# A change to a kernel

A Trainium2 kernel in Tile. Each change is traced through the code before it is run; then its result is given, and at the end why.

## The inputs

From the reference program:

~~~python
D_MODEL = 1024
BATCH = 1
SEQ = 512
DEPTH = 1
D_MIX = D_MODEL
D_LRU = D_MIX // 2
D_ATTN = D_MIX - D_LRU
LRU_BLOCKS = 8
LRU_BLOCK_W = D_LRU // LRU_BLOCKS
CONV_W = 4
LRU_C = 8.0
N_HEADS = 8
HEAD_DIM = D_ATTN // N_HEADS
MOBA_BLOCK = 256
MOBA_TOPK = 3
Q_CHUNK = 16
EPS = 1e-6
D_IN = 2 * D_LRU + 4 * D_ATTN
kernel_name = "hymba_rglru_moba_adaln_layer"
_drawn_inputs = setup_inputs
def setup_inputs(seed: int = 0) -> dict:
    key = jax.random.key(seed)
    ks = jax.random.split(key, 16)
    f32 = jnp.float32
    x = jax.random.normal(ks[0], (BATCH, SEQ, D_MODEL), f32)
    c = jax.random.normal(ks[1], (BATCH, D_MODEL), f32)
    w_ada = jax.random.normal(ks[2], (DEPTH, D_MODEL, 3 * D_MODEL), f32) * D_MODEL ** -0.5
    b_ada = jax.random.normal(ks[3], (DEPTH, 3 * D_MODEL), f32) * 0.01
    norm_g = 1.0 + 0.02 * jax.random.normal(ks[4], (DEPTH, D_MODEL), f32)
    w_in = jax.random.normal(ks[5], (DEPTH, D_MODEL, D_IN), f32) * D_MODEL ** -0.5
    conv_w = jax.random.normal(ks[6], (DEPTH, CONV_W, D_LRU), f32) * CONV_W ** -0.5
    conv_b = jax.random.normal(ks[7], (DEPTH, D_LRU), f32) * 0.01
    lru_wa = jax.random.normal(ks[8], (DEPTH, LRU_BLOCKS, LRU_BLOCK_W, LRU_BLOCK_W), f32) * LRU_BLOCK_W ** -0.5
    lru_ba = jax.random.normal(ks[9], (DEPTH, D_LRU), f32) * 0.01
    lru_wi = jax.random.normal(ks[10], (DEPTH, LRU_BLOCKS, LRU_BLOCK_W, LRU_BLOCK_W), f32) * LRU_BLOCK_W ** -0.5
    lru_bi = jax.random.normal(ks[11], (DEPTH, D_LRU), f32) * 0.01
    a0 = jax.random.uniform(ks[12], (DEPTH, D_LRU), f32, minval=0.9, maxval=0.999)
    lru_lambda = jnp.log(a0) - jnp.log1p(-a0)
    q_norm_g = 1.0 + 0.02 * jax.random.normal(ks[13], (DEPTH, HEAD_DIM), f32)
    k_norm_g = 1.0 + 0.02 * jax.random.normal(ks[14], (DEPTH, HEAD_DIM), f32)
    w_out = jax.random.normal(ks[15], (DEPTH, D_MIX, D_MODEL), f32) * D_MIX ** -0.5
    return {"x": x, "c": c, "w_ada": w_ada, "b_ada": b_ada, "norm_g": norm_g, "w_in": w_in,
            "conv_w": conv_w, "conv_b": conv_b, "lru_wa": lru_wa, "lru_ba": lru_ba,
            "lru_wi": lru_wi, "lru_bi": lru_bi, "lru_lambda": lru_lambda,
            "q_norm_g": q_norm_g, "k_norm_g": k_norm_g, "w_out": w_out}
def setup_inputs(seed=0):
    import zlib
    import numpy as np
    out = dict(_drawn_inputs(seed))
    spreads = {}
    factors = {'b_ada': 4.207,
     'norm_g': 5.327,
     'conv_b': 19.75,
     'lru_ba': 64.0,
     'lru_bi': 60.21,
     'q_norm_g': 8.0,
     'k_norm_g': 8.0}
    for name, (base, spread) in spreads.items():
        noise = np.random.default_rng([zlib.crc32(name.encode()), seed]).standard_normal(out[name].shape)
        drawn = base * np.exp(spread * noise) if base else spread * noise
        out[name] = __import__('jax').numpy.asarray(drawn.astype(out[name].dtype))
    for name, factor in factors.items():
        out[name] = (out[name] * factor).astype(out[name].dtype)
    return out
~~~

## The kernel

This version passes the check below.

~~~python
from collections import deque
from contextlib import ExitStack
import concourse.bass as bass
import concourse.tile as tile
from concourse import mybir
from concourse.masks import make_identity
from concourse._compat import with_exitstack
F32 = mybir.dt.float32
F32R = mybir.dt.float32r
BF16 = mybir.dt.bfloat16
AF = mybir.ActivationFunctionType
ALU = mybir.AluOpType
AX = mybir.AxisListType
MULT, ADD, SUB, MAX = ALU.mult, ALU.add, ALU.subtract, ALU.max
P = 128
S = 512
D = 1024
KT = D // P
NT = S // P
NH = 8
EPS = 1e-6
NEG = -3.0e38
C_C, C_BSH, C_BSC, C_NG, C_CW, C_CB, C_BA, C_LAM, C_GQ, C_GK = 0, 8, 16, 24, 32, 48, 52, 60, 64, 65
NCOL = 66
NSLOT = 71
RESERVE = 10
SAME, SWITCH = 0.13, 0.1
EPS_PICK, ALPHA = 0.2, 0.1
NSTAGE = 3
NC1 = 896
T0, TK, LEAD, NWARM, WSTEP = 15.5, 5.2, 4.0, 18, 0.35
class Buf:
    def __init__(self, name, kind, dt=F32, n=512, bank=None, t=None):
        self.name, self.kind, self.dt, self.n, self.bank, self.t = name, kind, dt, n, bank, t
        self.ops, self.state, self.prev, self.left, self.unit = [], {}, None, 0, None
    def f(self):
        return self.t.bitcast(F32)
class Op:
    def __init__(self, i, fn, costs, out_lat):
        self.i, self.fn, self.costs, self.out_lat = i, fn, costs, out_lat
        self.preds, self.succs, self.bufs = set(), [], []
        self.dl, self.start, self.fin, self.eng = None, None, None, None
class Plan:
    LAT = {"PE": 0.25, "ACT": 0.22, "DVE": 0.2, "POOL": 0.22, "DMA": 2.1}
    def __init__(self, pe_t0, window, dma_window, bias):
        self.bias = bias
        self.ops, self.pe_t, self.banks, self.wides = [], pe_t0, {}, {}
        self.window, self.dma_window = window, dma_window
    def slot(self, name, dt=F32, n=512):
        return Buf(name, "slot", dt, n)
    def bank(self, name, i):
        b = Buf(name, "bank", bank=i)
        b.prev = self.banks.get(i)
        self.banks[i] = b
        return b
    def wide(self, name, i, shape, dt=F32):
        b = Buf(name, "wide", dt, shape)
        b.unit, b.prev = i, self.wides.get(i)
        self.wides[i] = b
        return b
    def op(self, fn, costs, reads=(), writes=(), out_lat=None, dl=None, rel=0.0, window=None, sbuf=None, bulk=False, bias=None, mode="full"):
        o = Op(len(self.ops), fn, costs, out_lat)
        o.mode = mode
        o.bulk, o.bias = bulk, self.bias if bias is None else bias
        o.est, o.sbuf, o.free = rel, True, window
        for lst, wr in ((reads, False), (writes, True)):
            for x in lst:
                b, key = x if isinstance(x, tuple) else (x, None)
                if b.prev is not None and not b.ops:
                    o.preds.update(b.prev.ops)
                for k2, (ws, rs) in b.state.items():
                    if key is None or k2 is None or key == k2:
                        o.preds.update(ws)
                        if wr:
                            o.preds.update(rs)
                if wr:
                    if key is None:
                        b.state = {}
                    b.state[key] = ([o], [])
                else:
                    b.state.setdefault(key, ([], []))[1].append(o)
                if not b.ops or b.ops[-1] is not o:
                    b.ops.append(o)
                o.bufs.append(b)
                if b.kind == "bank":
                    o.sbuf = False
        if sbuf is not None:
            o.sbuf = sbuf
        o.preds.discard(o)
        for p in o.preds:
            p.succs.append(o)
        o.own = "PE" in costs and dl is None
        if "PE" in costs:
            o.dl = o.want = self.pe_t
            self.pe_t += costs["PE"]
        if dl is not None:
            o.dl = dl
        self.ops.append(o)
        return o
    @staticmethod
    def locks(o, e):
        return e == "POOL" or (e == "DVE" and o.sbuf)
    def schedule(self):
        for o in reversed(self.ops):
            c = min(o.costs.values())
            lat = max(self.LAT[e] for e in o.costs)
            best = [s.dl - (0 if "PE" in o.costs and "PE" in s.costs else lat) - c for s in o.succs]
            if o.dl is not None:
                best.append(o.dl)
            o.dl = min(best)
        for o in self.ops:
            seen = []
            for b in o.bufs:
                if b not in seen:
                    seen.append(b)
                    b.left += 1
            o.bufs = seen
            o.np = len(o.preds)
        free = {"slot": [(0.0, i) for i in range(NSLOT)], "stage": [(0.0, i) for i in range(NSTAGE)]}
        eng = {"PE": 0.0, "ACT": 0.0, "DVE": 0.0, "POOL": 0.0, "DMA": 1.0}
        ready = [o for o in self.ops if o.np == 0]
        order, port, late, mode = [], 0.0, 0.0, "full"
        while ready:
            best = None
            for o in ready:
                st = o.est
                ok = True
                need = {}
                for b in o.bufs:
                    if b.kind in free and b.unit is None:
                        need[b.kind] = need.get(b.kind, 0) + 1
                if (need and "PE" not in o.costs) or "DMA" in o.costs:
                    wide = o.free if o.free is not None else self.dma_window if "DMA" in o.costs else self.window
                    st = max(st, o.dl + late - wide)
                for kind, n in need.items():
                    if kind == "slot" and o.bulk and len(free[kind]) < n + RESERVE:
                        ok = False
                        break
                    if len(free[kind]) < n:
                        ok = False
                        break
                    st = max(st, sorted(free[kind])[n - 1][0])
                if not ok:
                    continue
                e, s = min(((e, max(st, eng[e], port if self.locks(o, e) else 0.0)) for e in o.costs),
                           key=lambda es: es[1] + o.costs[es[0]] + o.bias.get(es[0], 0.0))
                if e == "PE" and o.mode != mode:
                    s += SWITCH
                o.cand = (e, s)
                if best is None or s < best[0]:
                    best = (s, o)
            if best is None:
                raise RuntimeError("no buffer left: " + str([[b.name for b in o.bufs] for o in ready][:5]))
            s0, o0 = best
            e0 = o0.cand[0]
            o = min((r for r in ready if getattr(r, "cand", None) and r.cand[0] == e0 and r.cand[1] <= s0 + EPS_PICK),
                    key=lambda r: r.cand[1] + ALPHA * r.dl)
            for r in ready:
                if r is not o:
                    r.cand = None
            e, s = o.cand
            o.eng, o.start, o.fin = e, s, s + o.costs[e]
            eng[e] = o.fin
            if self.locks(o, e):
                port = o.fin
            if e == "PE":
                mode = o.mode
            if e == "PE" and o.own:
                late = max(0.0, s - o.want)
            for b in o.bufs:
                if b.kind in free and b.unit is None:
                    free[b.kind].sort()
                    b.unit = free[b.kind].pop(0)[1]
            for b in o.bufs:
                b.left -= 1
                if b.left == 0 and b.kind in free:
                    free[b.kind].append((max(x.fin for x in b.ops) + 0.1, b.unit))
            ready.remove(o)
            order.append(o)
            for q in o.succs:
                q.np -= 1
                q.est = max(q.est, o.fin + (0 if e == "PE" and "PE" in q.costs else SAME if e in q.costs
                                            else self.LAT[e] + (0.08 if "PE" in q.costs else 0.0)))
                if q.np == 0:
                    ready.append(q)
        order.sort(key=lambda o: (o.start, o.i))
        return order
def c_act(n, ap=0, ps=False):
    return (0.052 if ps else 0.095) + n / 1200 + 0.093 * ap
def c_dve(n, ap=0, ps=False, fast=False):
    return 0.07 + (n / 2 if fast else n) / 960 + 0.065 * ap
def c_tt(n):
    return {"DVE": c_dve(n), "POOL": 0.13 + 0.00225 * n}
def c_mm(n, k=1):
    return k * (0.0133 + n / 2400)
@with_exitstack
def hybrid_layer_kernel(ctx: ExitStack, tc, x, small, bgate, wbd, wad, w1, wp, out):
    nc = tc.nc
    act, dve, pool, pe, sp = nc.scalar, nc.vector, nc.gpsimd, nc.tensor, nc.sync
    ctx.enter_context(tc.manual_schedule())
    cp = ctx.enter_context(tc.tile_pool(name="cp", bufs=1))
    ps = ctx.enter_context(tc.tile_pool(name="ps", bufs=1, space=bass.MemoryType.PSUM))
    pl = Plan(13.0, 26.0, 40.0, {"DVE": 0.5})
    op, slot, bank, wide = pl.op, pl.slot, pl.bank, pl.wide
    def fixed(name, shape, dt=F32):
        return Buf(name, "fixed", t=cp.tile(shape, dt, name=name))
    def copy(dst, d_ap, src, s_ap, n, psum=False, scale=None, reads=(), bulk=False, bias=None):
        ap = 0 if scale is None else 1
        def fn(e):
            if e is act:
                act.activation(d_ap(), s_ap(), AF.Copy, scale=1.0 if scale is None else scale())
            elif scale is None:
                dve.tensor_copy(d_ap(), s_ap())
            else:
                dve.tensor_scalar(d_ap(), s_ap(), scale(), None, op0=MULT)
        return op(fn, {"ACT": c_act(n, ap, psum), "DVE": c_dve(n, ap, psum, not psum)}, [src, *reads], [dst],
                  bulk=bulk, bias=bias)
    def tt(dst, d_ap, a, a_ap, b, b_ap, n, alu, psum=False, dve_only=False):
        def fn(e):
            e.tensor_tensor(d_ap(), a_ap(), b_ap(), op=alu)
        costs = {"DVE": c_dve(n)} if psum or dve_only else c_tt(n)
        return op(fn, costs, [a, b], [dst])
    def split(src, s_ap, n, name, bulk=False, dve_only=False):
        h, l = slot(name + "h", F32R, n), slot(name + "l", F32R, n)
        copy(h, lambda: h.t[:, :n], src, s_ap, n, bulk=bulk)
        tt(l, lambda: l.t[:, :n], src, s_ap, h, lambda: h.f()[:, :n], n, SUB,
           dve_only=dve_only)
        return h, l
    def dma(fn, mb, writes, extra=0.0, **kw):
        ndma[0] += 1
        if ndma[0] < 45 and "dl" not in kw:
            kw["dl"] = 0.001 * ndma[0]
        return op(lambda e: fn(), {"DMA": 0.05 + mb * 2.55 + extra}, [], writes, out_lat=2.0, **kw)
    ndma = [0]
    sm = fixed("sm", [P, NCOL])
    dma(lambda: sp.dma_start(sm.t, small), 0.06, [sm])
    xw = [wide(f"x{i}", i, (2, D)) for i in range(2)]
    for t in range(NT):
        dma(lambda t=t: sp.dma_start(xw[t // 2].t[:, t % 2, :], x[t * P:(t + 1) * P, :]), 0.5, [(xw[t // 2], t)],
            1.0 if t == 2 else 0.1)
    ident, ones = fixed("ident", [P, P]), fixed("ones", [P, P])
    maskf = fixed("maskf", [P, 512])
    warm, nhalf = fixed("warm", [P, 128], BF16), fixed("nhalf", [P, 8])
    op(lambda e: make_identity(nc, ident.t), {"POOL": 0.6}, [], [ident])
    op(lambda e: dve.memset(ones.t, 1.0), {"DVE": 0.1}, [], [ones])
    onesr = fixed("onesr", [P, P], F32R)
    op(lambda e: dve.tensor_copy(onesr.t, ones.t), {"DVE": 0.15}, [ones], [onesr])
    op(lambda e: dve.memset(warm.t, 0.0), {"DVE": 0.1}, [], [warm])
    op(lambda e: dve.memset(nhalf.t, -0.5), {"DVE": 0.1}, [], [nhalf])
    def mk_mask(e):
        pool.memset(maskf.t, 0.0)
        pool.affine_select(maskf.t[:, 384:], maskf.t[:, 384:], pattern=[[-1, P]], compare_op=ALU.is_ge, fill=NEG,
                           base=0, channel_multiplier=1)
    op(mk_mask, {"POOL": 0.8}, [], [maskf])
    def col(base, i=0, n=1):
        return sm.t[:, base + i:base + i + n]
    cs, hb, gqk = fixed("cs", [P, 8]), fixed("hb", [P, 8]), fixed("gqk", [P, 1])
    gm, ga_ = fixed("gm", [P, 8, 2]), fixed("gad", [P, 8, 2])
    op(lambda e: act.activation(cs.t, col(C_C, 0, 8), AF.Tanh, scale=0.5), {"ACT": 0.2}, [sm], [cs])
    def mk_cs(e):
        dve.scalar_tensor_tensor(cs.t, cs.t, 1.0, col(C_C, 0, 8), op0=ADD, op1=MULT)
        dve.tensor_scalar(cs.t, cs.t, 0.5, None, op0=MULT)
    op(mk_cs, {"DVE": 0.2}, [sm], [cs])
    csz = fixed("csz", [P, 8, 32])
    op(lambda e: pool.memset(csz.t, 0.0), {"POOL": 0.3}, [], [csz])
    op(lambda e: dve.tensor_copy(csz.t[:, :, 0:1], cs.t.unsqueeze(2)), {"DVE": 0.1}, [cs], [csz], sbuf=False)
    def mk_gm(e):
        dve.memset(gm.t[:, :, 0:1], 1.0)
        dve.tensor_copy(gm.t[:, :, 1:2], col(C_NG, 0, 8).unsqueeze(2))
        dve.tensor_copy(ga_.t[:, :, 0:1], col(C_BSH, 0, 8).unsqueeze(2))
        dve.scalar_tensor_tensor(ga_.t[:, :, 1:2], col(C_BSC, 0, 8).unsqueeze(2), 1.0, gm.t[:, :, 1:2], op0=ADD,
                                 op1=MULT)
    op(mk_gm, {"DVE": 0.4}, [sm], [gm, ga_], sbuf=False)
    op(lambda e: dve.tensor_scalar(hb.t, col(C_BA, 0, 8), 0.5, None, op0=MULT), {"DVE": 0.1}, [sm], [hb], sbuf=False)
    op(lambda e: dve.scalar_tensor_tensor(gqk.t, col(C_GQ), 0.125, col(C_GK), op0=MULT, op1=MULT),
       {"DVE": 0.1}, [sm], [gqk], sbuf=False)
    nl, ex, den, z, z2, po = (fixed(n_, [P, 4]) for n_ in ("nl", "ex", "den", "zz", "z2", "po"))
    sp4, sn4 = fixed("sp4", [P, 4]), fixed("sn4", [P, 4])
    lam = col(C_LAM, 0, 4)
    def sp_a(e):
        dve.tensor_scalar(nl.t, lam, -1.0, None, op0=MULT)
        dve.tensor_tensor(ex.t, lam, nl.t, op=MAX)
    op(sp_a, {"DVE": 0.2}, [sm], [nl, ex], sbuf=False)
    op(lambda e: act.activation(ex.t, ex.t, AF.Exp, scale=-1.0), {"ACT": 0.2}, [], [ex])
    def tiny(fn, reads, writes, n=1, rel=0.0):
        op(lambda e: fn(), {"DVE": 0.13 * n}, reads, writes, sbuf=False, rel=rel)
    tiny(lambda: dve.tensor_scalar(den.t, ex.t, 2.0, None, op0=ADD), [ex], [den])
    tiny(lambda: dve.reciprocal(den.t, den.t), [], [den])
    tiny(lambda: dve.tensor_tensor(z.t, ex.t, den.t, op=MULT), [ex, den], [z])
    tiny(lambda: dve.tensor_tensor(z2.t, z.t, z.t, op=MULT), [z], [z2])
    tiny(lambda: dve.tensor_scalar(po.t, z2.t, 2.0 / 17.0, None, op0=MULT), [z2], [po])
    for d in (15, 13, 11, 9, 7, 5, 3):
        tiny(lambda d=d: dve.scalar_tensor_tensor(po.t, po.t, 2.0 / d, z2.t, op0=ADD, op1=MULT), [z2], [po])
    tiny(lambda: dve.scalar_tensor_tensor(po.t, po.t, 2.0, z.t, op0=ADD, op1=MULT), [z], [po])
    tiny(lambda: dve.tensor_scalar(nl.t, nl.t, 0.0, None, op0=MAX), [], [nl])
    tiny(lambda: dve.tensor_tensor(sp4.t, po.t, nl.t, op=ADD), [po, nl], [sp4])
    tiny(lambda: dve.tensor_scalar(sn4.t, sp4.t, -4.0, None, op0=MULT), [sp4], [sn4])
    tiny(lambda: dve.tensor_scalar(sp4.t, sp4.t, 4.0, None, op0=MULT), [], [sp4])
    xs = [wide(f"xs{i}", 2 + i, (4, S)) for i in range(2)]
    x_ring = deque([0, 1, 2, 6, 7])
    EDL = 9.0
    for t in range(NT):
        w = xw[t // 2]
        ss, r, nh = fixed(f"ss{t}", [P, 2]), fixed(f"r{t}", [P, 1]), 1 if t < 2 else 2
        for i in range(nh):
            def sq(e, t=t, w=w, ss=ss, i=i, n=D // nh):
                junk = xs[1].t.rearrange("p k s -> p (k s)")[:, (t % 2) * D + i * n:(t % 2) * D + (i + 1) * n]
                src = w.t[:, t % 2, i * n:(i + 1) * n]
                if e is act:
                    act.activation(junk, src, AF.Square, accum_out=ss.t[:, i:i + 1])
                else:
                    dve.scalar_tensor_tensor(junk, src, 1.0, src, op0=MULT, op1=MULT, accum_out=ss.t[:, i:i + 1])
            op(sq, {"ACT": c_act(D // nh, 1) + 0.1 * nh, "DVE": c_dve(D // nh) + 0.15}, [(w, t)],
               [(xs[1], ("j", t % 2, i)), (ss, i)], bias={})
        def ms(e, ss=ss, r=r, nh=nh):
            if nh == 2:
                dve.tensor_tensor(r.t, ss.t[:, 0:1], ss.t[:, 1:2], op=ADD)
            dve.tensor_scalar(r.t, r.t if nh == 2 else ss.t[:, 0:1], 1.0 / D, EPS, op0=MULT, op1=ADD)
        op(ms, {"DVE": 0.1 * nh}, [ss], [r], sbuf=False)
        op(lambda e, r=r: pool.tensor_tensor(r.t, r.t, nhalf.t[:, 0:1], op=ALU.pow), {"POOL": 0.5}, [nhalf], [r])
        def xr_(e, t=t, w=w, r=r):
            v = w.t[:, t % 2, :]
            dve.tensor_scalar(v, v, r.t, None, op0=MULT)
        op(xr_, {"DVE": c_dve(D, 1, fast=True)}, [r], [(w, t)])
    def x_tr(t, i):
        x_ring.rotate(-1)
        b, w = bank(f"xT{t}{i}", x_ring[-1]), xw[t // 2]
        def fn(e):
            for k in range(4):
                c0 = (4 * i + k) * P
                pe.transpose(b.t[:, k * P:(k + 1) * P], w.t[:, t % 2, c0:c0 + P], ident.t)
        op(fn, {"PE": 0.45}, [(w, t), ident], [b], dl=EDL + t + 7.0 * i)
        src = lambda: b.t.rearrange("p (k s) -> p k s", k=4)
        dst = lambda: xs[i].t[:, :, t * P:(t + 1) * P]
        copy((xs[i], t), dst, b, src, 512, psum=True, reads=[(xs[i], ("j", u, h)) for u in (0, 1) for h in (0, 1)] if i else [],
             bias={})
    NA, NB = 512, NC1 - 512
    warm_ps2 = bank("warm2", 5)
    T_ = [T0 + TK * i for i in range(KT)]
    GROUPS, PEADA = ((0,), (1,), (2,), (3, 4), (5, 6), (7,)), (4, 1, 0)
    for i in range(NWARM):
        op(lambda e: [pe.matmul(warm_ps2.t[:, :P], warm.t, warm.t, start=True, stop=True) for _ in range(4)],
           {"PE": 0.4}, [warm], [warm_ps2], dl=40.0, rel=1.0 + WSTEP * i)
    pl.pe_t = 11.0
    misc = bank("misc", 3)
    acc1 = []
    gs = fixed("gs", [P, 8, 2])
    hh, hl, ada, W1 = [None] * KT, [None] * KT, {}, {}
    def load_ada(i):
        ks = GROUPS[i]
        n = len(ks)
        nd = KT // n
        acc = slot(f"ada{i}", n=256 * n)
        part = bank(f"adap{i}", PEADA[i]) if i < len(PEADA) else None
        for r in range(n):
            st = Buf(f"st{i}{r}", "stage")
            for q in range(2):
                dma(lambda st=st, q=q, r=r: sp.dma_start(st.t[:, q * 1024:(q + 1) * 1024],
                                                         wad[ks[0] + r, :, q * 1024:(q + 1) * 1024]), 0.5, [(st, q)],
                    (0.1, 0.3, 0.1)[i] if i < 3 else 0.0)
            if part is not None:
                for q in range(2):
                    def mm(e, q=q, st=st):
                        for j in range(4):
                            d = 4 * q + j
                            pe.matmul(part.t[32 * j:32 * j + 32, :256], csz.t[:, d, :],
                                      st.t[:, d * 256:(d + 1) * 256], start=q == 0, stop=q == 1,
                                      tile_position=(0, 32 * j))
                    op(mm, {"PE": 0.55}, [(st, q), csz], [part], dl=T_[ks[0]] - 5 + q, mode="col32")
                op(lambda e: act.activation(acc.t[:, :256], part.t[:, :256], AF.Copy), {"ACT": c_act(256, 0, True)},
                   [part], [acc], dl=T_[ks[0]] - 3.5)
                continue
            for j in range(nd):
                def stt(e, st=st, j=j, d=nd * r + j):
                    w, c_ = st.t[:, j * 256 * n:(j + 1) * 256 * n], cs.t[:, d:d + 1]
                    if d == 0:
                        dve.tensor_scalar(acc.t[:, :256 * n], w, c_, None, op0=MULT)
                    else:
                        dve.scalar_tensor_tensor(acc.t[:, :256 * n], w, c_, acc.t[:, :256 * n], op0=MULT, op1=ADD)
                op(stt, {"DVE": c_dve(256 * n, 1, fast=r + j == 0)}, [(st, j * 2 // nd), cs], [acc])
        for q, k in enumerate(ks):
            ada[k] = (acc, 256 * q)
    def load_w(k):
        a, b = slot(f"wa{k}"), slot(f"wb{k}", n=NB)
        dma(lambda: sp.dma_start(a.t, w1[k, :, :512]), 0.25, [a])
        dma(lambda: sp.dma_start(b.t[:, :NB], w1[k, :, 512:]), 0.25 * NB / 512, [b])
        W1[k] = (split(a, lambda: a.t, 512, f"wA{k}", dve_only=k < 2),
                 split(b, lambda: b.t[:, :NB], NB, f"wB{k}", dve_only=k < 2))
    def gs_make(k, n):
        def mm(e):
            for k2 in range(k, k + n):
                acc, c0 = ada[k2]
                for o in (0, 1):
                    pe.matmul(misc.t[:, 2 * k2 + o:2 * k2 + o + 1], acc.t[:, c0 + o * P:c0 + (o + 1) * P],
                              ones.t[:, 0:1], start=True, stop=True)
        op(mm, {"PE": 0.43 * n}, [ada[k][0], ones], [(misc, k)], dl=T_[k] - LEAD)
        g = gs.t[:, k:k + n, :]
        def mk(e):
            m = misc.t[:, 2 * k:2 * (k + n)].rearrange("p (k o) -> p k o", o=2)
            dve.tensor_tensor(g, m, gm.t[:, k:k + n, :], op=MULT)
            dve.tensor_tensor(g, g, ga_.t[:, k:k + n, :], op=ADD)
        op(mk, {"DVE": 0.25}, [(misc, k), gm, ga_], [(gs, k)], sbuf=False)
    def h_make(k):
        src = lambda: xs[k // 4].t[:, k % 4, :]
        key = next(ks[0] for ks in GROUPS if k in ks)
        sh, g = gs.t[:, k, 0:1], gs.t[:, k, 1:2]
        hf = slot(f"hf{k}")
        xkeys = [(xs[k // 4], t) for t in range(NT)]
        def mk_h(dst, e):
            if e is act:
                act.activation(dst.t, src(), AF.Identity, bias=sh, scale=g)
            else:
                dve.tensor_scalar(dst.t, src(), g, sh, op0=MULT, op1=ADD)
        op(lambda e: mk_h(hf, e), {"ACT": c_act(512, 2)}, [*xkeys, (gs, key)], [hf])
        hh[k], hl[k] = slot(f"h{k}h", F32R), slot(f"h{k}l", F32R)
        if k < 2:
            op(lambda e: mk_h(hh[k], e), {"DVE": c_dve(512, 2, fast=True)}, [*xkeys, (gs, key)], [hh[k]])
        else:
            op(lambda e: act.activation(hh[k].t, hf.t, AF.Copy) if e is act else dve.tensor_copy(hh[k].t, hf.t),
               {"ACT": c_act(512), "DVE": c_dve(512, fast=True)}, [hf], [hh[k]])
        tt(hl[k], lambda: hl[k].t, hf, lambda: hf.t, hh[k], lambda: hh[k].f(), 512, SUB, dve_only=k < 2)
    def mm1(k, j, terms):
        g, c0 = (0, j * P) if j < 4 else (1, (j - 4) * P)
        acc, (wh, wl) = acc1[j], W1[k][g]
        todo = [((wh, hh[k]), (wl, hh[k]), (wh, hl[k]))[i] for i in terms]
        def fn(e):
            for i, (a, b) in zip(terms, todo):
                pe.matmul(acc.t, a.t[:, c0:c0 + P], b.t, start=k == 0 and i == 0, stop=k == KT - 1 and i == 2)
        op(fn, {"PE": c_mm(512, len(terms))}, [*{t for ab in todo for t in ab}], [acc])
    load_ada(0)
    load_w(0)
    for t in range(NT):
        for i in range(2):
            x_tr(t, i)
    load_ada(1)
    gs_make(0, 1)
    h_make(0)
    load_w(1)
    load_ada(2)
    acc1 += [bank(f"xl{j}", 4 + j) for j in range(4)] + [bank(f"gl{j}", j) for j in range(NC1 // P - 4)]
    gs_make(1, 1)
    h_make(1)
    load_w(2)
    load_ada(3)
    for k in range(KT):
        pl.pe_t = T_[k]
        if k + 3 < KT:
            load_w(k + 3)
        if k in (1, 3):
            load_ada((k + 7) // 2)
        nj = len(acc1)
        for i, (j, terms) in enumerate([(j, (0, 1)) for j in range(nj)] + [(j, (2,)) for j in range(nj)]):
            mm1(k, j, terms)
            if i == 1 and k + 2 < KT:
                ks = next(g for g in GROUPS if k + 2 in g)
                if k + 2 == ks[0]:
                    gs_make(k + 2, len(ks))
                h_make(k + 2)
    xl_ps, gl_ps = acc1[:4], acc1[4:]
    def w_piece(i, n=4):
        st = Buf(f"wp{i}", "stage")
        dma(lambda: sp.dma_start(st.t[:, :n * 512], wp[i, :, :n * 512]), 0.25 * n, [st])
        return [split(st, lambda j=j: st.t[:, j * 512:(j + 1) * 512], 512, f"w{i}_{j}", True) for j in range(n)]
    gacc, gbc = [], []
    GW = 60.0
    def gate_acc():
        for hf in range(2):
            g = slot(f"ga{hf}")
            op(lambda e, g=g: pool.memset(g.t, 0.0), {"POOL": 0.5}, [], [g], window=GW)
            dma(lambda g=g, hf=hf: sp.dma_start(g.t[0:1, :], bgate[:, hf * 512:(hf + 1) * 512]), 0.01, [g], window=GW)
            gacc.append(g)
        for i in range(4):
            st = Buf(f"wg{i}", "stage")
            dma(lambda st=st, i=i: sp.dma_start(st.t, wp[4 + i]), 1.0, [st], window=GW)
            for dd in range(2):
                for hf in range(2):
                    def stt(e, st=st, dd=dd, hf=hf, d=2 * i + dd):
                        w = st.t[:, dd * 1024 + hf * 512:dd * 1024 + (hf + 1) * 512]
                        dve.scalar_tensor_tensor(gacc[hf].t, w, cs.t[:, d:d + 1], gacc[hf].t, op0=MULT, op1=ADD)
                    op(stt, {"DVE": c_dve(512, 1)}, [st, cs], [gacc[hf]])
    def gate_bc(b_):
        for hf in range(2):
            b = bank(f"gb{hf}", b_[hf])
            g_h, g_l = split(gacc[hf], lambda hf=hf: gacc[hf].t, 512, f"gas{hf}")
            def mm(e, b=b, g_h=g_h, g_l=g_l):
                pe.matmul(b.t, onesr.t, g_h.t, start=True, stop=False)
                pe.matmul(b.t, onesr.t, g_l.t, start=False, stop=True)
            op(mm, {"PE": c_mm(512, 2)}, [onesr, g_h, g_l], [b])
            g = slot(f"gbc{hf}")
            copy(g, lambda g=g: g.t, b, lambda b=b: b.t, 512, psum=True)
            gbc.append(g)
    def z_half(accs, wk, natural, first, hooks=()):
        for a, acc in enumerate(accs):
            for j in range(4):
                kt = (0 if first else 4) + j
                wh, wl = wk[j]
                def fn(e, a=a, acc=acc, j=j, kt=kt, wh=wh, wl=wl):
                    for p, (hx, wx) in enumerate(((hh, wh), (hl, wh), (hh, wl))):
                        s0, s1 = first and j == 0 and p == 0, (not first) and j == 3 and p == 2
                        if natural:
                            pe.matmul(acc.t, hx[kt].t[:, a * P:(a + 1) * P], wx.t, start=s0, stop=s1)
                        else:
                            pe.matmul(acc.t, wx.t[:, a * P:(a + 1) * P], hx[kt].t, start=s0, stop=s1)
                op(fn, {"PE": c_mm(512, 3)}, [hh[kt], hl[kt], wh, wl], [acc])
            if a < len(hooks) and hooks[a] is not None:
                hooks[a]()
    wb_ = slot("wbd")
    dma(lambda: sp.dma_start(wb_.t, wbd), 0.25, [wb_], dl=35.0)
    wbh, wbl = split(wb_, lambda: wb_.t, 512, "wbd")
    xc, gg, ti, aa_, wv, yl = ([None] * 4 for _ in range(6))
    def conv(j):
        c = xc[j] = slot(f"xc{j}")
        op(lambda e: act.activation(c.t, xl_ps[j].t, AF.Identity, bias=col(C_CB, j), scale=col(C_CW, 12 + j)),
           {"ACT": c_act(512, 2, True)}, [xl_ps[j], sm], [c])
        for lag in (1, 2, 3):
            op(lambda e, lag=lag: dve.scalar_tensor_tensor(
                c.t[:, lag:], xl_ps[j].t[:, :S - lag], col(C_CW, 4 * (3 - lag) + j), c.t[:, lag:], op0=MULT, op1=ADD),
               {"DVE": c_dve(512, 1, True)}, [xl_ps[j], sm], [c])
    def silu2(src, name):
        g = slot(name)
        op(lambda e: act.activation(g.t, src.t, AF.Tanh, scale=0.5), {"ACT": c_act(512, 0, True)}, [src], [g])
        op(lambda e: dve.scalar_tensor_tensor(g.t, g.t, 1.0, src.t, op0=ADD, op1=MULT), {"DVE": c_dve(512, 0, True)},
           [src], [g])
        return g
    def gates(j, b_):
        pb = [bank(f"pr{j}{i}", b_[i]) for i in range(2)]
        xs_h, xs_l = split(xc[j], lambda: xc[j].t, 512, f"xcs{j}")
        def mm(e):
            for i, (w, v_) in enumerate(((wbh, xs_h), (wbl, xs_h), (wbh, xs_l))):
                for q in range(2):
                    r = slice(64 * q, 64 * q + 64)
                    pe.matmul(pb[q].t, w.t[r, j * P:(j + 1) * P], v_.t[r, :], start=i == 0, stop=i == 2)
        op(mm, {"PE": c_mm(512, 3)}, [wbh, wbl, xs_h, xs_l], pb, mode="row")
        tr, t_ = slot(f"tr{j}"), slot(f"t_{j}")
        ti[j], aa_[j], wv[j] = slot(f"ti{j}"), slot(f"aa{j}"), slot(f"wv{j}")
        for i, dst in enumerate((tr, ti[j])):
            for q in range(2):
                def th(e, i=i, q=q, dst=dst):
                    r = slice(64 * i, 64 * i + 64)
                    act.activation(dst.t[64 * q:64 * q + 64, :], pb[q].t[r, :], AF.Tanh,
                                   bias=hb.t[r, 2 * j + q:2 * j + q + 1], scale=0.5)
                op(th, {"ACT": c_act(512, 1, True)}, [(pb[q], i), hb], [(dst, q)])
        op(lambda e: act.activation(aa_[j].t, tr.t, AF.Exp, bias=sn4.t[:, j:j + 1], scale=sn4.t[:, j:j + 1]),
           {"ACT": c_act(512, 2)}, [tr, sn4], [aa_[j]])
        op(lambda e: act.activation(t_.t, tr.t, AF.Tanh, bias=sp4.t[:, j:j + 1], scale=sp4.t[:, j:j + 1]),
           {"ACT": c_act(512, 2)}, [tr, sp4], [t_])
        tt(wv[j], lambda: wv[j].t, aa_[j], lambda: aa_[j].t, aa_[j], lambda: aa_[j].t, 512, MULT)
        def w_(e):
            dve.scalar_tensor_tensor(wv[j].t, wv[j].t, 1.0, t_.t, op0=ADD, op1=MULT)
            dve.memset(wv[j].t[:, 0:1], 1.0)
        op(w_, {"DVE": c_dve(512) + 0.07}, [t_], [wv[j]])
        op(lambda e: dve.scalar_tensor_tensor(ti[j].t, ti[j].t, 1.0, xc[j].t, op0=ADD, op1=MULT),
           {"DVE": c_dve(512)}, [xc[j]], [ti[j]])
    def lru_sqrt():
        def fn(e):
            for j in range(4):
                act.activation(wv[j].t, wv[j].t, AF.Sqrt, scale=1.0 / 16.0)
        op(fn, {"ACT": 4 * c_act(512) + 2.6}, [], [*wv])
    def lru_scan(j):
        w, c = wv[j], xc[j]
        tt(w, lambda: w.t, w, lambda: w.t, ti[j], lambda: ti[j].t, 512, MULT)
        op(lambda e: dve.tensor_tensor_scan(c.t, aa_[j].t, w.t, 0.0, op0=MULT, op1=ADD), {"DVE": 1.13},
           [aa_[j], w], [c])
    def lru_out(j):
        c = xc[j]
        tt(c, lambda: c.t, c, lambda: c.t, gg[j], lambda: gg[j].t, 512, MULT)
        yl[j] = split(c, lambda: c.t, 512, f"yl{j}")
    qTh, qTl, kTh, kTl = (wide(n_, i, (4, S), F32R) for i, n_ in enumerate(("qTh", "qTl", "kTh", "kTl")))
    qn = {}
    def qk_norm(src, key):
        sq = slot(f"n{key[0]}{key[1]}")
        m = fixed(f"ms{key[0]}{key[1]}", [P, 8])
        def r3(a):
            return a.rearrange("p (h d) -> p h d", h=NH)
        op(lambda e: act.activation(sq.t, src.t, AF.Square), {"ACT": c_act(512, 0, True)}, [src], [sq])
        def red(e):
            dve.tensor_reduce(m.t, r3(sq.t), axis=AX.X, op=ADD)
            dve.tensor_scalar(m.t, m.t, 1.0 / 64.0, EPS, op0=MULT, op1=ADD)
        op(red, {"DVE": 0.8}, [sq], [m], sbuf=False)
        op(lambda e: pool.tensor_tensor(m.t, m.t, nhalf.t, op=ALU.pow), {"POOL": 1.65}, [nhalf], [m])
        op(lambda e: dve.tensor_tensor(r3(sq.t), r3(src.t), m.t.unsqueeze(2).to_broadcast([P, NH, 64]), op=MULT),
           {"DVE": c_dve(512, 0, True)}, [src, m], [sq])
        qn[key] = sq
    def qk_tr(key, b_):
        which, t = key
        b = bank(f"T{which}{t}", b_)
        s_ = qn.pop(key)
        def fn(e):
            for hp in range(4):
                pe.transpose(b.t[:, hp * P:(hp + 1) * P], s_.t[:, hp * P:(hp + 1) * P], ident.t)
        op(fn, {"PE": 0.44}, [s_, ident], [b])
        th, tl = (kTh, kTl) if which == "k" else (qTh, qTl)
        def src():
            return b.t.rearrange("p (h s) -> p h s", h=4)
        def dst(x_):
            return x_[:, :, t * P:(t + 1) * P]
        sc = (lambda: gqk.t) if which == "k" else None
        copy((th, t), lambda: dst(th.t), b, src, 512, psum=True, scale=sc, reads=[gqk])
        op(lambda e: dve.scalar_tensor_tensor(dst(tl.t), src(), gqk.t if which == "k" else 1.0, dst(th.f()),
                                              op0=MULT, op1=SUB), {"DVE": c_dve(512, 1, True)},
           [b, (th, t), gqk], [(tl, t)])
    vt, gga, ya, Pb, Tb, pv, yy, wo = [], [None] * 4, {}, {}, {}, {}, {}, []
    t_ring, u_ring = deque([1, 2]), deque([0])
    def take(ring):
        ring.rotate(-1)
        return ring[-1]
    def st_qk(a, hp):
        for t in (a + 1, a):
            n = (t + 1) * P
            bb = [bank(f"S{t}{hp}{e_}", 4 + 2 * (t - a) + e_) for e_ in range(2)]
            def fn(e, t=t, n=n, bb=bb):
                for i, (x_, y_) in enumerate(((qTh, kTh), (qTh, kTl), (qTl, kTh))):
                    for e_ in range(2):
                        r = slice(64 * e_, 64 * e_ + 64)
                        pe.matmul(bb[e_].t[:, :n], x_.t[r, hp, t * P:(t + 1) * P], y_.t[r, hp, 0:n], start=i == 0,
                                  stop=i == 2)
            op(fn, {"PE": c_mm(n, 3)}, [(qTh, t), (qTl, t)]
               + [(x_, i) for x_ in (kTh, kTl) for i in range(t + 1)], bb, mode="row")
            for e_ in range(2):
                softmax(t, hp, e_, n, bb[e_])
    def softmax(t, hp, e_, n, b):
        st = fixed(f"st{t}{hp}{e_}", [P, 3])
        p_ = slot(f"P{t}{hp}{e_}")
        op(lambda e: dve.tensor_tensor_reduce(p_.t[:, :n], b.t[:, :n], maskf.t[:, 512 - n:], -1.0, -NEG, op0=ADD,
                                              op1=ALU.min, accum_out=st.t[:, 0:1]),
           {"DVE": c_dve(n) + 0.08}, [b, maskf], [p_, (st, 0)])
        op(lambda e: act.activation(p_.t[:, :n], p_.t[:, :n], AF.Exp, bias=st.t[:, 0:1], scale=-1.0,
                                    accum_out=st.t[:, 1:2]),
           {"ACT": c_act(n, 2)}, [(st, 0)], [p_, (st, 1)])
        op(lambda e: dve.reciprocal(st.t[:, 2:3], st.t[:, 1:2]), {"DVE": 0.08}, [(st, 1)], [(st, 2)], sbuf=False)
        def scl(e):
            if e is act:
                act.activation(p_.t[:, :n], p_.t[:, :n], AF.Copy, scale=st.t[:, 2:3])
                return
            e.tensor_scalar(p_.t[:, :n], p_.t[:, :n], st.t[:, 2:3], 1.0, op0=MULT, op1=MULT)
        op(scl, {"POOL": 0.24 + n / 1200, "DVE": c_dve(n, 1, fast=True), "ACT": c_act(n, 1)}, [(st, 2)], [p_])
        Pb[t, hp, e_] = p_
    def st_tr(a, hp):
        for e_ in range(2):
            lo, hi = Pb.pop((a, hp, e_)), Pb.pop((a + 1, hp, e_))
            for c in range((a + 2) // 2):
                b, pt = bank(f"PT{a}{hp}{e_}{c}", take(t_ring)), slot(f"pt{a}{hp}{e_}{c}")
                todo = [(256 * (kb % 2) + 128 * i, kb, p_) for kb in (2 * c, 2 * c + 1)
                        for i, p_ in enumerate((lo, hi)) if kb <= a]
                if 2 * c + 1 > a:
                    todo.append((256, a + 1, hi))
                def fn(e, b=b, todo=todo):
                    for o_, kb, p_ in todo:
                        pe.transpose(b.t[:, o_:o_ + P], p_.t[:, kb * P:(kb + 1) * P], ident.t)
                op(fn, {"PE": 0.109 * len(todo)}, [lo, hi, ident], [b])
                n = 128 * len(todo)
                copy(pt, lambda pt=pt, n=n: pt.t[:, :n], b, lambda b=b, n=n: b.t[:, :n], n, psum=True)
                Tb.setdefault((a, hp), {})[e_, c] = pt
    def st_pv(a, hp):
        if hp % 2 == 0:
            pv[a] = bank(f"pv{a}{hp}", 3)
            yy[a] = slot(f"y{a}{hp}")
        pt, b, y_, h0 = Tb.pop((a, hp)), pv[a], yy[a], 256 * (hp % 2)
        def fn(e):
            for kb in range(a + 2):
                n, o_ = (256, 0) if kb <= a else (128, 128)
                for e_ in range(2):
                    hd = 2 * hp + e_
                    pe.matmul(b.t[64 * e_:64 * e_ + 64, h0 + o_:h0 + o_ + n], vt[kb].t[:, hd * 64:(hd + 1) * 64],
                              pt[e_, kb // 2].t[:, 256 * (kb % 2):256 * (kb % 2) + n], start=kb == 0, stop=kb == a + 1)
        op(fn, {"PE": 0.26 + 0.435 * (a + 1)}, [*pt.values(), *vt[:a + 2]], [(b, hp)], mode="col")
        op(lambda e: dve.scalar_tensor_tensor(y_.t[:, h0:h0 + 256], b.t[:, h0:h0 + 256], 0.5,
                                              gga[hp].t[:, a * P:(a + 2) * P], op0=MULT, op1=MULT),
           {"DVE": c_dve(256)}, [(b, hp), gga[hp]], [(y_, hp)])
        if hp % 2 == 1:
            ya[a, hp // 2] = split(y_, lambda: y_.t, 512, f"ya{a}{hp}")
    def unit(t, dh, c=0, cn=512, last=False):
        b = bank(f"u{t}{dh}{c}", take(u_ring))
        a = t - t % 2
        for kt in range(KT):
            wh, wl = wo[dh][kt]
            if kt < 4:
                (yh, yl_), c0 = yl[kt], t * P
            else:
                (yh, yl_), c0 = ya[a, (kt - 4) // 2], 256 * (kt % 2) + (t - a) * P
            def fn(e, wh=wh, wl=wl, yh=yh, yl_=yl_, c0=c0, kt=kt):
                for i, (y_, w) in enumerate(((yh, wh), (yl_, wh), (yh, wl))):
                    pe.matmul(b.t[:, :cn], y_.t[:, c0:c0 + P], w.t[:, c:c + cn], start=kt == 0 and i == 0,
                              stop=kt == KT - 1 and i == 2)
            op(fn, {"PE": c_mm(cn, 3)}, [wh, wl, yh, yl_], [b])
        tmp = slot(f"o{t}{dh}{c}")
        o = dh * 512 + c
        tt(tmp, lambda: tmp.t[:, :cn], b, lambda: b.t[:, :cn], gbc[dh], lambda: gbc[dh].t[:, c:c + cn], cn, MULT,
           psum=True)
        xr = slot(f"xr{t}{dh}{c}")
        dma(lambda: sp.dma_start(xr.t[:, :cn], x[t * P:(t + 1) * P, o:o + cn]), 0.25 * cn / 512, [xr], window=12.0)
        tt(tmp, lambda: tmp.t[:, :cn], xr, lambda: xr.t[:, :cn], tmp, lambda: tmp.t[:, :cn], cn, ADD, dve_only=last)
        op(lambda e: sp.dma_start(out[t * P:(t + 1) * P, o:o + cn], tmp.t[:, :cn]), {"DMA": 0.7 * cn / 512}, [tmp], [],
           out_lat=2.0, dl=pl.pe_t + 3.0)
    def g_tile(w4, name):
        b = bank(name, take(u_ring))
        for kt in range(KT):
            wh, wl = w4[kt // 4]
            def fn(e, kt=kt, wh=wh, wl=wl):
                c0 = (kt % 4) * P
                for p, (hx, wx) in enumerate(((hh, wh), (hl, wh), (hh, wl))):
                    pe.matmul(b.t, wx.t[:, c0:c0 + P], hx[kt].t, start=kt == 0 and p == 0,
                              stop=kt == KT - 1 and p == 2)
            op(fn, {"PE": c_mm(512, 3)}, [hh[kt], hl[kt], wh, wl], [b])
        return silu2(b, name)
    for j in range(4):
        conv(j)
    for j in range(3):
        gg[j] = silu2(gl_ps[j], f"gg{j}")
    zb = [3, 0, 1, 2]
    kb_ = [bank(f"k{t}", zb[t]) for t in range(4)]
    z_half(kb_, w_piece(0), True, True, [None, None, None, lambda: (gates(0, (4, 5)), gates(1, (6, 7)))])
    z_half(kb_, w_piece(1), True, False, [None, None, lambda: (gates(2, (4, 5)), gates(3, (6, 7)))])
    for t in range(4):
        qk_norm(kb_[t], ("k", t))
    qb_ = [bank(f"q{t}", zb[t]) for t in range(4)]
    z_half(qb_, w_piece(2), True, True, [None] + [lambda t=t: qk_tr(("k", t), 4 + t) for t in range(3)])
    lru_sqrt()
    z_half(qb_, w_piece(3), True, False, [lambda: qk_tr(("k", 3), 7)])
    for t in range(4):
        qk_norm(qb_[t], ("q", t))
    for j in range(4):
        lru_scan(j)
    vb = [bank(f"v{t}", zb[t]) for t in range(4)]
    z_half(vb, w_piece(8), True, True, [None] + [lambda t=t: qk_tr(("q", 3 - t), 4 + t) for t in range(3)])
    z_half(vb, w_piece(9), True, False, [lambda: qk_tr(("q", 0), 7)])
    for t in range(4):
        v_ = slot(f"vt{t}")
        copy(v_, lambda v_=v_: v_.t, vb[t], lambda t=t: vb[t].t, 512, psum=True)
        vt.append(v_)
    gate_acc()
    filler = deque()
    def gate_tiles(i, names):
        def first(i=i):
            wk = w_piece(i, 2 * len(names))
            for h_, (lst, j) in enumerate(names):
                filler.append(lambda h_=h_, lst=lst, j=j, wk=wk: lst.__setitem__(
                    j, g_tile(wk[2 * h_:2 * h_ + 2], f"g{i}{h_}")))
        return first
    groups = [gate_tiles(10, ((gga, 0), (gga, 1))), gate_tiles(11, ((gga, 2), (gga, 3))),
              gate_tiles(12, ((gg, 3),))]
    def fill():
        if not filler and groups:
            groups.pop(0)()
        if filler:
            filler.popleft()()
    items = [(a, hp) for a in (2, 0) for hp in range(4)]
    st_qk(*items[0])
    fill()
    for i in range(len(items)):
        if i + 1 < len(items):
            st_qk(*items[i + 1])
        fill()
        if i < 3:
            fill()
        if i == 2:
            gate_bc((3, 3))
            for j in range(4):
                lru_out(j)
            for dh in range(2):
                wo.append(w_piece(13 + 2 * dh) + w_piece(14 + 2 * dh))
        st_tr(*items[i])
        st_pv(*items[i])
        if i == 3:
            filler += [lambda t=t, dh=dh: unit(t, dh) for t in (3, 2) for dh in (0, 1)]
    while filler:
        fill()
    u_ring = deque([4, 5, 0])
    unit(1, 0)
    unit(1, 1)
    unit(0, 0)
    unit(0, 1, 0, 256)
    unit(0, 1, 256, 256, True)
    handle = {"PE": pe, "ACT": act, "DVE": dve, "POOL": pool, "DMA": sp}
    n = 0
    for o in pl.schedule():
        for b in o.bufs:
            if b.t is None:
                n += 1
                if b.kind == "bank":
                    b.t = ps.tile([P, 512], F32, name=f"{b.name}_{n}", tag=f"b{b.bank}", bufs=1)
                elif b.kind == "wide":
                    b.t = cp.tile([P, *b.n], b.dt, name=f"{b.name}_{n}", tag=f"wide{b.unit}", bufs=1)
                else:
                    w = b.n if b.kind == "slot" else 2048
                    b.t = cp.tile([P, w], b.dt, name=f"{b.name}_{n}", tag=f"{b.kind}{b.unit}", bufs=1)
        o.fn(handle[o.eng])
def kernel(**inputs):
    import numpy as np
    import concourse.bacc as _bacc
    from concourse.bass_utils import run_bass_kernel_spmd as _run
    A = {n: np.asarray(v) for n, v in inputs.items()}
    x = np.ascontiguousarray(A["x"][0])
    w_ada, w_in, w_out = A["w_ada"][0], A["w_in"][0], A["w_out"][0]
    b_ada = A["b_ada"][0]
    def cols(v):
        return v.reshape(-1, P).T
    cw = A["conv_w"][0]
    gate_b = np.concatenate([A[n][0].reshape(NH, 64).T for n in ("lru_ba", "lru_bi")])
    small = np.concatenate(
        [cols(A["c"][0]), cols(b_ada[:D]), cols(b_ada[D:2 * D]), cols(A["norm_g"][0])]
        + [cols(cw[i]) for i in range(4)]
        + [cols(A["conv_b"][0]), gate_b, cols(A["lru_lambda"][0]),
           cols(np.tile(A["q_norm_g"][0], 2)), cols(np.tile(A["k_norm_g"][0], 2))], axis=1)
    bgate = b_ada[2 * D:].reshape(1, D)
    wbd = np.concatenate([np.stack(A[n][0], axis=1).reshape(64, 4, 2, 64) for n in ("lru_wa", "lru_wi")], axis=3)
    wbd = wbd.transpose(2, 0, 1, 3).reshape(P, 512)
    wa = w_ada.reshape(KT, P, 3, KT, P)
    wa_ss = wa[:, :, :2].transpose(3, 1, 0, 2, 4)
    pairs = wa_ss[3:7].reshape(2, 2, P, 2, 4, 256).transpose(0, 3, 2, 4, 1, 5)
    wad = np.concatenate([wa_ss[:3].reshape(3, P, 2048), pairs.reshape(4, P, 2048), wa_ss[7:].reshape(1, P, 2048)])
    w1 = w_in.reshape(KT, P, 3072)[:, :, :NC1]
    wi = w_in.reshape(KT, P, 3072).transpose(1, 0, 2)
    def group(w):
        w = w.reshape(P, -1, 2048)
        return [w[:, i] for i in range(w.shape[1])]
    def tiles(c, n=2):
        t = np.zeros((P, 2, 1024), np.float32)
        for i in range(n):
            t[:, i] = wi[:, :, c + i * P:c + (i + 1) * P].reshape(P, -1)
        return [t.reshape(P, 2048)]
    gate_w = wa[:, :, 2].reshape(KT, P, D).transpose(1, 0, 2)
    wo = w_out.reshape(KT, P, D).transpose(1, 0, 2)
    pieces = (group(wi[:, :, 1536:2048]) + group(wi[:, :, 1024:1536]) + group(gate_w)
              + group(wi[:, :, 2048:2560]) + tiles(2560) + tiles(2816) + tiles(896, 1) + group(wo[:, :, :512])
            + group(wo[:, :, 512:]))
    wp = np.stack(pieces)
    nc = _bacc.Bacc("TRN2", target_bir_lowering=False, num_devices=1)
    arrays, args = {}, []
    for name, a in (("x", x), ("small", small), ("bgate", bgate), ("wbd", wbd), ("wad", wad), ("w1", w1), ("wp", wp)):
        a = np.ascontiguousarray(a)
        arrays[f"in_{name}_dram"] = a
        args.append(nc.dram_tensor(f"in_{name}_dram", a.shape, mybir.dt.from_np(a.dtype), kind="ExternalInput").ap())
    args.append(nc.dram_tensor("out_0_dram", (S, D), F32, kind="ExternalOutput").ap())
    with tile.TileContext(nc) as tc:
        hybrid_layer_kernel(tc, *args)
    r = _run(nc, [arrays], core_ids=[0])
    return r.results[0]["out_0_dram"].reshape(1, S, D)
~~~

## The check

Each version is built for the chip and then run in the instruction-level simulator with its race detector on. The run must end, and the outputs must be finite and agree with the reference within bounds. A version can fail by a data race, a semaphore race, a deadlock, NaN or inf, wrong values, a read of memory that it has not written, or a refusal by the build. The simulator fills memory that was never written with NaN and refuses most reads of bytes that still belong to an earlier tile. Tile gives a tile its slot at its first write; tiles of one tag take their slots in the order in which the code first writes them, while other ready work may be reordered; a deadlock over slots is found when the kernel is built.

## Change 1, to the kernel above

~~~diff
--- before.py
+++ after.py
@@ -604,26 +604,34 @@
     def take(ring):
         ring.rotate(-1)
         return ring[-1]
-    def st_qk(a, hp):
-        for t in (a + 1, a):
-            n = (t + 1) * P
-            bb = [bank(f"S{t}{hp}{e_}", 4 + 2 * (t - a) + e_) for e_ in range(2)]
-            def fn(e, t=t, n=n, bb=bb):
-                for i, (x_, y_) in enumerate(((qTh, kTh), (qTh, kTl), (qTl, kTh))):
-                    for e_ in range(2):
-                        r = slice(64 * e_, 64 * e_ + 64)
-                        pe.matmul(bb[e_].t[:, :n], x_.t[r, hp, t * P:(t + 1) * P], y_.t[r, hp, 0:n], start=i == 0,
-                                  stop=i == 2)
-            op(fn, {"PE": c_mm(n, 3)}, [(qTh, t), (qTl, t)]
-               + [(x_, i) for x_ in (kTh, kTl) for i in range(t + 1)], bb, mode="row")
+    def st_qk(a, hps):
+        for hp in hps:
+            bb = {}
             for e_ in range(2):
-                softmax(t, hp, e_, n, bb[e_])
-    def softmax(t, hp, e_, n, b):
+                if a:
+                    for t in (a + 1, a):
+                        bb[t, e_] = (bank(f"S{t}{hp}{e_}", 4 + 2 * (t - a) + e_), 0)
+                else:
+                    b = bank(f"S{hp}{e_}", 4 + 2 * (hp - hps[0]) + e_)
+                    bb[1, e_], bb[0, e_] = (b, 0), (b, 2 * P)
+            for t in (a + 1, a):
+                n = (t + 1) * P
+                def fn(e, t=t, n=n, hp=hp, bb=bb):
+                    for i, (x_, y_) in enumerate(((qTh, kTh), (qTh, kTl), (qTl, kTh))):
+                        for e_ in range(2):
+                            r, (b, c0) = slice(64 * e_, 64 * e_ + 64), bb[t, e_]
+                            pe.matmul(b.t[:, c0:c0 + n], x_.t[r, hp, t * P:(t + 1) * P], y_.t[r, hp, 0:n],
+                                      start=i == 0, stop=i == 2)
+                op(fn, {"PE": c_mm(n, 3)}, [(qTh, t), (qTl, t)] + [(x_, i) for x_ in (kTh, kTl) for i in range(t + 1)],
+                   [(bb[t, e_][0], t) for e_ in range(2)], mode="row")
+                for e_ in range(2):
+                    softmax(t, hp, e_, n, *bb[t, e_])
+    def softmax(t, hp, e_, n, b, c0):
         st = fixed(f"st{t}{hp}{e_}", [P, 3])
         p_ = slot(f"P{t}{hp}{e_}")
-        op(lambda e: dve.tensor_tensor_reduce(p_.t[:, :n], b.t[:, :n], maskf.t[:, 512 - n:], -1.0, -NEG, op0=ADD,
-                                              op1=ALU.min, accum_out=st.t[:, 0:1]),
-           {"DVE": c_dve(n) + 0.08}, [b, maskf], [p_, (st, 0)])
+        op(lambda e: dve.tensor_tensor_reduce(p_.t[:, :n], b.t[:, c0:c0 + n], maskf.t[:, 512 - n:], -1.0, -NEG,
+                                              op0=ADD, op1=ALU.min, accum_out=st.t[:, 0:1]),
+           {"DVE": c_dve(n) + 0.08}, [(b, t), maskf], [p_, (st, 0)])
         op(lambda e: act.activation(p_.t[:, :n], p_.t[:, :n], AF.Exp, bias=st.t[:, 0:1], scale=-1.0,
                                     accum_out=st.t[:, 1:2]),
            {"ACT": c_act(n, 2)}, [(st, 0)], [p_, (st, 1)])
@@ -744,7 +752,7 @@
             groups.pop(0)()
         if filler:
             filler.popleft()()
-    items = [(a, hp) for a in (2, 0) for hp in range(4)]
+    items = [(2, (hp,)) for hp in range(4)] + [(0, (0, 1)), (0, (2, 3))]
     st_qk(*items[0])
     fill()
     for i in range(len(items)):
@@ -759,8 +767,11 @@
                 lru_out(j)
             for dh in range(2):
                 wo.append(w_piece(13 + 2 * dh) + w_piece(14 + 2 * dh))
-        st_tr(*items[i])
-        st_pv(*items[i])
+        a, hps = items[i]
+        for hp in hps:
+            st_tr(a, hp)
+        for hp in hps:
+            st_pv(a, hp)
         if i == 3:
             filler += [lambda t=t, dh=dh: unit(t, dh) for t in (3, 2) for dh in (0, 1)]
     while filler:
~~~

### Trace

1. The diff, hunk by hunk.
- `st_qk(a, hps)` loops over heads. For a=2 it keeps one bank per (t, e_): 4, 5 for t=2 and 6, 7 for t=3. For a=0 one bank per (hp, e_) holds t=1 at columns 0..255 and t=0 at columns 256..383. Heads hps[0] use banks 4, 5 and the next head 6, 7. Bank writes become keyed, `(bb[t, e_][0], t)`.
- `softmax` gains `c0`, reads `b.t[:, c0:c0 + n]` and declares `(b, t)`.
- `items` has six entries: four for a=2, then `(0, (0, 1))` and `(0, (2, 3))`.
- The loop body runs all `st_tr` of an item, then all `st_pv`.

2. Shapes and operands. For t=1, n=256; for t=0, n=128 at c0=256, so the last column is 383 of 512 and one matmul stays in one 2 KiB bank. `maskf.t[:, 512 - n:]` starts at 384 for n=128 and at 256 for n=256, unchanged. The reduction has one PSUM input and one SBUF input, which VectorE may take. Closures: `fn` binds t, n, hp and bb by default; `softmax` has its own `c0`. All legal.

3. Can the second group's start flag spoil the first? The Trainium skill's PSUM page says a `first_mm` matmul clears the written bits, not the data, of the whole bank in the quadrants written. Each op's `fn` emits its three terms per bank without a break on PE, and matmuls complete in order. The t=1 group is therefore finished when t=0 starts, or the reverse. The finished values stay, since nothing adds to them later.

4. Can VectorE read t=1 while PE writes t=0 in the same bank? The two accesses carry different keys, so the plan does not order them. Both belong to one PSUM tile, however, and Tile serializes two engines in one bank of a tensor. This costs a stall and makes no conflict.

5. Item indices. `fill()` runs once, then twice at each of i=0, 1, 2. Before `st_pv(2, 0)` three fills have been requested, giving gga 0, 1 and 2. Before i=1's `st_pv` five have run, so gga[3] and gg[3] exist before `lru_out` at i=2. `items[3]` is still (2, (3,)), so the t=3 and t=2 output units follow ya[2, 1]. Trips 4 and 5 take two of the four units, and `while filler` drains the rest.

6. Heads in `st_tr` and `st_pv`. For hps (0, 1): the transposes of heads 0 and 1 run, then `st_pv(0, 0)` makes pv[0] in bank 3 and yy[0], and `st_pv(0, 1)` uses them and splits. `Tb` is keyed by (a, hp), so nothing collides. For (2, 3) the same holds with a fresh pv and y.

7. Now the ordering of bank reuse. A new Buf inherits its predecessor's accesses only here: `if b.prev is not None and not b.ops: o.preds.update(b.prev.ops)`. Only the first op recorded on the Buf gets these predecessors. Take S00 (hp 0, e_ 0) in bank 4, whose `prev` is the a=2, t=2, hp=3, e_=0 Buf.
- Op X, t=1: `b.ops` is empty, so X gets all ops of that earlier Buf. The state becomes {1: ...}.
- Op Y, t=0: `b.ops` holds X, so nothing is inherited from `prev`. The key test `key is None or k2 is None or key == k2` compares 0 with 1 and fails, so X is no predecessor either.

Y's predecessors are thus only the q and k tiles for t=0. In the old code each t had its own Buf written with key None, so each op inherited its `prev`.

8. Does anything else hold Y back? The window test is `(need and "PE" not in o.costs) or "DMA" in o.costs`; Y is a PE op with bank buffers only, so neither arm applies. Banks are not in `free`. Its `st` is simply `est`: when `qk_tr(("q", 0), 7)` and its copies are done, during the second half of the v projection. The same holds for the t=0 ops of all four heads, those of heads 2 and 3 included, whose banks 4..7 should follow heads 0 and 1.

9. Does the deadline keep Y in place? The picker takes the lowest `s`, then the lowest `s + ALPHA * dl` among that engine's candidates with start within `EPS_PICK` = 0.2 µs. While another PE op can start within 0.2 µs, Y's late deadline loses. When none can, Y is chosen, since its `s` is at most PE's current time plus `SWITCH` 0.1.

10. Are there such gaps before a=2 ends? Four a=2 heads share banks 4..7, each `st_qk` waiting for the prior head's reductions on VectorE (0.07 + 512/960 + 0.08, about 0.68 µs for t=3, twice). The g tiles all use bank 0, so each waits for the previous `silu2`: about 0.48 µs on ACT, 0.6 µs on VectorE, plus two latencies near 0.2 µs. PV waits for reduction, Exp, reciprocal, scaling, transposes and copies. Gaps above 0.2 µs over those tens of µs are very probable, and four ready Y ops stand by to fill them. The exact schedule cannot be computed by hand.

11. What happens when Y goes early, say between a=2 hp 0 and hp 1? Emission is by start, and `b.t = ps.tile(..., tag="b4", bufs=1)` is made at Y. On PE the order becomes: S(2, hp 0), Y in the S00 tile, S(2, hp 1) in a new b4 tile, and later X in the S00 tile. S(2, hp 1) must wait for S00's slot to be released, and the release depends on all of S00's accessors, X included. X stands behind S(2, hp 1) on PE. Each waits on the other: a cycle over slots.

12. Could the existing `(b, hp)` keys on pv refute this? There the second writer needs its own `pt` tiles, made from softmax work of the same phase, so data ties it near the right place. `misc` has no earlier Buf in bank 3. Y has no such tie: its operands are ready a whole phase ahead.

13. Forecast. Values, flags, columns and bank collisions close. The fault is the lost bank predecessor of the t=0 score op for a=0: the plan is free to hoist it ahead of earlier users of banks 4..7, which with one slot per tag would end in a slot deadlock at build time. It depends on a PE gap, which is likely though not calculated. With no gap, the kernel would pass.

Verdict before the run: it deadlocks (chance of passing: 17 in 100).

### Result

The version deadlocked.

~~~text
DeadlockException: Deadlock detected!
Tile xr300_372_1978 (needed by I-1979, InstDMACopy from kernel.py::699) is waiting for a slot of tag 'slot3' of pool 'cp' (bufs=1); all of that tag's slots are held by aa0_285_1568.
Tile S220_305_1655 (needed by I-1657, InstMatmult from kernel.py::623) is waiting for a slot of tag 'b4' of pool 'ps' (bufs=1); all of that tag's slots are held by S00_281_1553.
If the tiles on a line above must be live at the same time, raise bufs= for their tag or give some of them another tag.
  line 846, in kernel: with tile.TileContext(nc) as tc:
~~~

## Trying a fix

Step 7 found the fault and step 11 its cycle. In the message `S220` (t=2, hp=2, e_=0) waits for `b4`, held by `S00`, the shared a=0 Buf. The `slot3` line, `xr300` behind `aa0`, is likely a consequence. Every key's first op has to inherit `prev`; the other keyed Bufs share the rule.

~~~diff
--- before.py
+++ after.py
@@ -67,5 +67,5 @@
             for x in lst:
                 b, key = x if isinstance(x, tuple) else (x, None)
-                if b.prev is not None and not b.ops:
+                if b.prev is not None and (not b.ops or key not in b.state):
                     o.preds.update(b.prev.ops)
                 for k2, (ws, rs) in b.state.items():
~~~

The t=0 score op finds key 0 absent and inherits all ops of the earlier Buf, so neither a=0 write can precede `S230` in bank 4, and banks 5 to 7 follow likewise. The second `pv` writer and the later `kTh` and `qTh` writes also gain edges, all to ops recorded earlier, so no cycle arises. The risk is the altered plan: slots may run short or an ordering hidden so far may show. That weighs little against a direct cure. Chance of passing: 83 in 100.

The patched version passed the check.

The run confirms that the keyed test removes the hoist and that the shared banks pass the check; the patched version was not run on a chip. The patch cures the fault, and keeps the change whole. It gives up only starts ahead of the previous user of the same bank or wide buffer. The run does not test the added edges of `pv`, `kTh` and `qTh` alone, nor prove that `xr300` was a consequence.

## Why change 1 failed

The deciding rule comes from the code: with one slot per bank tag, each op on a new bank Buf must follow that bank's previous Buf, whatever its key. `Plan.op` gave this order to the first recorded op alone. Before the change the condition was the same, but each score Buf had one unkeyed writer, which was its first op, and its reader followed that writer.

On a chip. The build stops while the instructions are being ordered, so no program exists and nothing reaches a chip.

The trace in hindsight. Step 7 decided it, and step 11 carried it to the slot cycle; its place, "say between a=2 hp 0 and hp 1", was offered as an example, while the blocked tile belongs to hp 2.

Steps 9 and 10 rested on an estimate that PE gaps would occur. The recounted costs hold (about 0.68 µs for the t=3 reduction, 0.48 and 0.60 µs for `silu2`), and the result settles that a hoist happened. One aside in step 8 is inexact: Y does not have "bank buffers only", since it also reads the wide q and k Bufs. The kind `wide` is not in `free` either, so the step's conclusion stands.

The points closed in steps 3 and 4, the shared start flag and the two engines in one bank, could not be tested by a version that stopped at the build. The patched version keeps that bank sharing and passed the check.

To carry over. When a change puts two separately keyed writers on one reused buffer of a hand-written planner, check that each of them, not only the first recorded, depends on the buffer's previous user; one with early-ready operands can be hoisted and take the single slot.
